# A change to a kernel

A Trainium2 kernel in Tile. Each change is traced through the code before it is run; then its result is given, and at the end why.

## The inputs

From the reference program:

~~~python
D_MODEL = 1024
BATCH = 1
SEQ = 1024
DEPTH = 1
HEAD_DIM = 64
NA_HEADS = 8
NA_WIDTH = NA_HEADS * HEAD_DIM
NA_KH = 8
NA_KW = 16
GRID_W = 64
SWA_Q_HEADS = 8
SWA_KV_HEADS = 2
SWA_WIDTH = SWA_Q_HEADS * HEAD_DIM
SWA_KV_WIDTH = SWA_KV_HEADS * HEAD_DIM
SWA_WINDOW = 128
SWA_BLOCK = 128
ROPE_THETA = 10000.0
MIX_WIDTH = NA_WIDTH + SWA_WIDTH
LN_EPS = 1e-5
MASK_VALUE = -1e30
SECTION_WIDTHS = (NA_WIDTH, NA_WIDTH, NA_WIDTH, NA_WIDTH, SWA_WIDTH, SWA_KV_WIDTH, SWA_KV_WIDTH, SWA_WIDTH)
IN_WIDTH = sum(SECTION_WIDTHS)
SPLIT_POINTS = tuple(sum(SECTION_WIDTHS[:i + 1]) for i in range(len(SECTION_WIDTHS) - 1))
DEEPNORM_ALPHA = (2.0 * DEPTH) ** 0.25
DEEPNORM_BETA = (8.0 * DEPTH) ** -0.25
kernel_name = "hymba_natten_swa_deepnorm_encoder"
_drawn_inputs = setup_inputs
def setup_inputs(seed: int = 0) -> dict:
    key = jax.random.key(seed)
    k_x, k_in, k_rpb, k_sink, k_out, k_g, k_b = jax.random.split(key, 7)
    x = jax.random.normal(k_x, (BATCH, SEQ, D_MODEL), jnp.float32)
    col_scale = jnp.concatenate([
        jnp.ones((2 * NA_WIDTH,), jnp.float32),
        jnp.full((NA_WIDTH,), DEEPNORM_BETA, jnp.float32),
        jnp.ones((NA_WIDTH + SWA_WIDTH + SWA_KV_WIDTH,), jnp.float32),
        jnp.full((SWA_KV_WIDTH,), DEEPNORM_BETA, jnp.float32),
        jnp.ones((SWA_WIDTH,), jnp.float32),
    ])
    w_in = jax.random.normal(k_in, (DEPTH, D_MODEL, IN_WIDTH), jnp.float32) * (D_MODEL ** -0.5) * col_scale
    rel_pos_bias = 0.02 * jax.random.normal(k_rpb, (DEPTH, NA_HEADS, 2 * NA_KH - 1, 2 * NA_KW - 1), jnp.float32)
    sink_logits = 0.5 * jax.random.normal(k_sink, (DEPTH, SWA_Q_HEADS), jnp.float32)
    w_out = jax.random.normal(k_out, (DEPTH, MIX_WIDTH, D_MODEL), jnp.float32) * (MIX_WIDTH ** -0.5) * DEEPNORM_BETA
    ln_gain = 1.0 + 0.02 * jax.random.normal(k_g, (DEPTH, D_MODEL), jnp.float32)
    ln_bias = 0.02 * jax.random.normal(k_b, (DEPTH, D_MODEL), jnp.float32)
    return {"x": x, "w_in": w_in, "rel_pos_bias": rel_pos_bias, "sink_logits": sink_logits,
            "w_out": w_out, "ln_gain": ln_gain, "ln_bias": ln_bias}
def setup_inputs(seed=0):
    import zlib
    import numpy as np
    out = dict(_drawn_inputs(seed))
    spreads = {}
    factors = {'rel_pos_bias': 64.0, 'sink_logits': 64.0, 'ln_gain': 7.316, 'ln_bias': 7.415}
    for name, (base, spread) in spreads.items():
        noise = np.random.default_rng([zlib.crc32(name.encode()), seed]).standard_normal(out[name].shape)
        drawn = base * np.exp(spread * noise) if base else spread * noise
        out[name] = __import__('jax').numpy.asarray(drawn.astype(out[name].dtype))
    for name, factor in factors.items():
        out[name] = (out[name] * factor).astype(out[name].dtype)
    return out
~~~

## The kernel

This version passes the check below.

~~~python
from contextlib import ExitStack
import concourse.bass as bass
import concourse.tile as tile
from concourse import mybir
from concourse.masks import make_identity
F32 = mybir.dt.float32
F32R = mybir.dt.float32r
F16 = mybir.dt.float16
I32 = mybir.dt.int32
AF = mybir.ActivationFunctionType
ALU = mybir.AluOpType
S = 1024
D = 1024
HD = 64
GW = 64
ROWS = 16
KT = D // 128
ALPHA = 2.0 ** 0.25
EPS = 1e-5
NEG = -1e30
PSCALE = 2.0 ** 14
LTT, LPP, BP, BH, BR, ND, NA, NX, F1 = 1, 5, 2, 7, 3, 1, 1, 4, 0.2
NSPLIT, NP = 4, 2
ORDER = ["zb0", "z0", "zb1", "kb", "qb0", "z1", "qb1", "zb2", "qb2", "k0", "qb3", "zb3", "q0", "k1", "q1",
         "k2", "q2", "z2", "k3", "q3", "z3"]
NPRO = 6
FILL = ORDER[NPRO:]
FILL_AT = [0, 8, 17, 25, 33, 41, 49, 57, 66, 74, 81, 89, 97, 105, 112, 120, 123, 126, 128, 131, 134]
ZTAG = {"z3": "zv", "zb3": "zc", "z2": "zs"}
X1AT = 4
VA_AT = [50, 53, 56, 59]
WO_TAG = ("wr", "wr", "wr", "wh", "wl", "wh", "wl", "wh", "wl")
M_AT = [105, 112, 115]
WO_LD = [111, 112, 113, 121, 122, 123, 129, 130, 131]
WIN0 = (0, 8, 24, 40)
WINW = (24, 32, 32, 24)
NKEY = tuple(12 * w for w in WINW)
BOFF = (0, NKEY[0], NKEY[0], NKEY[0] + NKEY[1])
BTOT = 2 * (NKEY[0] + NKEY[1] + NKEY[3])
ROPE_PERM = list(range(0, 16)) + list(range(32, 48)) + list(range(16, 32)) + list(range(48, 64))
SWAP = list(range(16, 32)) + list(range(0, 16))
def hybrid_block(ctx, tc, xT, x, wt, wv, wo, bias, sink, gain, lbias, cos, sin, bmask, out):
    nc = tc.nc
    PS = bass.MemoryType.PSUM
    const = ctx.enter_context(tc.tile_pool(name="const", bufs=1))
    big = ctx.enter_context(tc.tile_pool(name="big", bufs=32))
    wp = ctx.enter_context(tc.tile_pool(name="wp", bufs=3))
    zp = ctx.enter_context(tc.tile_pool(name="zp", bufs=1))
    dram = ctx.enter_context(tc.tile_pool(name="dram", bufs=1, space=bass.MemoryType.DRAM))
    ps2 = ctx.enter_context(tc.tile_pool(name="ps2", bufs=2, space=PS))
    ps1 = ctx.enter_context(tc.tile_pool(name="ps1", bufs=1, space=PS))
    def bank(tag):
        bufs = {"pj": 2, "s": 3, "t": 2, "ot": 1}[tag]
        return (ps1 if bufs == 1 else ps2).tile([128, 512], F32, tag=tag, name=f"ps_{tag}", bufs=bufs)
    vd = dram.tile([4, S, 256], F16, name="vd")
    vwin = [dram.tile([4, ROWS, WINW[b] * 256], F16, name=f"vwin{b}") for b in range(4)]
    def half_tile(name):
        return big.tile([128, 512], F32R, tag="big", name=name)
    xh, xl = {}, {}
    for half in range(2):
        for k in range(KT):
            xh[half, k] = half_tile(f"xh{half}{k}")
            xl[half, k] = half_tile(f"xl{half}{k}")
    zt = {}
    def zslot(name, tag="z"):
        return zp.tile([128, S], F32, tag=tag, name=name, bufs=5 if tag == "z" else 1)
    identf = const.tile([128, 128], F32, name="identf")
    make_identity(nc, identf)
    vb = zp.tile([128, 8, 2, 2, HD], F16, tag="zv", name="vb", bufs=1)
    vsc = const.tile([128, 6], F32, name="vsc")
    vsch = const.tile([128, 6], F32, name="vsch")
    bm = const.tile([128, 384], F32, name="bm")
    sk = const.tile([128, 8], F32, name="sk")
    nsk = const.tile([128, 8], F32, name="nsk")
    raws, parts, tiles = {}, {}, {}
    def stk(kind):
        if kind == "q":
            return tiles["kq"].tile([128, S], F32R, tag="qs", name="qs", bufs=4)
        return tiles["kq"].tile([128, S], F32R, tag="ks", name="ks", bufs=8)
    ENG = ("act", "dve", "pool", "sp")
    queues = {e: [] for e in ENG}
    clock = {"step": None}
    class Op:
        def __init__(self, eng, fn, deps, prio):
            self.eng, self.fn, self.deps, self.step = eng, fn, [d for d in deps if d is not None], None
            self.prio, self.born, self.lag = prio, clock["step"], 2 if eng == "sp" else 0
        def emit(self):
            self.fn()
            self.step = -1 if clock["step"] is None else clock["step"]
    def enq(eng, fn, *deps, prio=1):
        op = Op(eng, fn, deps, prio)
        if clock["step"] is None:
            op.emit()
        else:
            queues[eng].append(op)
        return op
    def pop(eng, n):
        q = queues[eng]
        ready = [op for op in q if all(d.step is not None and d.step + d.lag < clock["step"] for d in op.deps)]
        for op in sorted(ready, key=lambda op: op.prio)[:n]:
            q.remove(op)
            op.emit()
    def need(*ops):
        for op in ops:
            if op.step is None:
                need(*op.deps)
                queues[op.eng].remove(op)
                op.emit()
    NH = 2 * len(ORDER)
    def w_load(m):
        if m < NH:
            raw = wp.tile([128, 4, 128], F32, tag="wr", name=f"wr{m}", bufs=3)
            nc.sync.dma_start(raw, wt[m // 2, m % 2])
            raws[m] = raw
    def w_split(m):
        if m >= NH:
            return
        def hi():
            h = wp.tile([128, 4, 128], F32R, tag="wh", name=f"wh{m}")
            l = wp.tile([128, 4, 128], F32R, tag="wl", name=f"wl{m}")
            parts[m] = (h, l)
            nc.scalar.copy(h, raws[m])
        def lo():
            h, l = parts[m]
            nc.gpsimd.tensor_sub(l, raws.pop(m), h.bitcast(F32))
        o = enq("act", hi, load_ops.get(("w", m)))
        o = enq("pool", lo, o)
        w_ops[m] = o
        load_ops["w", m + 3] = enq("sp", lambda: w_load(m + 3), o)
    w_ops, stk_ops, load_ops = {}, {}, {}
    stks = {}
    def split_q(p, half, src, dep=None):
        sl = slice(512 * half, 512 * half + 512)
        grid = not isinstance(p, str)
        ops = []
        def aps(j):
            if ("q", p, j) not in stks:
                stks["q", p, j] = stk("q")
            t = stks["q", p, j]
            a, o = slice(64 * j, 64 * j + 64), slice(64 - 64 * j, 128 - 64 * j)
            if grid:
                hi, lo = (t[r, sl].rearrange("p (b r c) -> p r b c", b=4, r=8) for r in (a, o))
                return hi, lo, src[a].rearrange("p (r b c) -> p r b c", b=4, r=8)
            return t[a, sl], t[o, sl], src[a]
        def hi(j):
            h, l, v = aps(j)
            nc.scalar.copy(h, v)
        def lo(j):
            h, l, v = aps(j)
            nc.vector.tensor_sub(l, v, h.bitcast(F32))
        prio = 0 if dep is None else 1
        for j in range(2):
            o = enq("act", lambda j=j: hi(j), dep, prio=prio)
            ops.append(enq("dve", lambda j=j: lo(j), o, prio=prio))
        stk_ops.setdefault(p, []).extend(ops)
        return ops
    def split_k(p, half, src, dep=None):
        sl = slice(512 * half, 512 * half + 512)
        ops, dup = [], []
        def aps(j):
            if ("kh", p, j) not in stks:
                stks["kh", p, j] = stk("kh")
                stks["kl", p, j] = stk("kl")
            return (stks["kh", p, j], stks["kl", p, j],
                    slice(64 * j, 64 * j + 64), slice(64 - 64 * j, 128 - 64 * j))
        def hi(j):
            h, l, a, o = aps(j)
            nc.scalar.activation(h[a, sl], src[a], AF.Copy, scale=0.125)
        def lo(j):
            h, l, a, o = aps(j)
            nc.vector.scalar_tensor_tensor(l[a, sl], src[a], 0.125, h[a, sl].bitcast(F32),
                                           op0=ALU.mult, op1=ALU.subtract)
        def dup_(j, w):
            h, l, a, o = aps(j)
            t = (h, l)[w]
            nc.gpsimd.tensor_copy(t[o, sl], t[a, sl])
        prio = 0 if dep is None else 1
        for j in range(2):
            o1 = enq("act", lambda j=j: hi(j), dep, prio=prio)
            o2 = enq("dve", lambda j=j: lo(j), o1, prio=prio)
            ops.append(o2)
            dup.append(enq("pool", lambda j=j: dup_(j, 0), o1))
            dup.append(enq("pool", lambda j=j: dup_(j, 1), o2))
        stk_ops.setdefault(p, []).extend(dup)
        return ops
    def rope(ps, half):
        live = clock["step"] is not None
        sl = slice(512 * half, 512 * half + 512)
        eng, mul = ("pool", nc.gpsimd) if live else ("dve", nc.vector)
        raw = tiles["ap"].tile([128, 512], F32, tag="va", name="rp_raw", bufs=5)
        sw = tiles["ap"].tile([128, 512], F32, tag="va", name="rp_sw", bufs=5)
        o1 = enq("act", lambda: nc.scalar.copy(raw, ps), prio=0)
        o2 = enq("dve", lambda: nc.vector.stream_shuffle(sw, raw, SWAP), o1)
        o3 = enq(eng, lambda: mul.tensor_mul(raw, raw, tiles["cos"][:, sl]), o2)
        o4 = enq(eng, lambda: mul.tensor_mul(sw, sw, tiles["sin"][:, sl]), o2)
        o5 = enq(eng, lambda: mul.tensor_add(raw, raw, sw), o3, o4)
        return raw, o1, o5
    def evac(name, half, ps):
        sl = slice(512 * half, 512 * half + 512)
        kind = name.rstrip("0123")
        p = int(name[-1]) if name[-1].isdigit() else 0
        if kind in ("kb", "qb"):
            raw, o1, o5 = rope(ps, half)
            if kind == "kb":
                split_k("b", half, raw, o5)
            else:
                split_q(f"b{p}", half, raw, o5)
            return [o1]
        if kind == "k":
            return split_k(p, half, ps)
        if kind == "q":
            return split_q(p, half, ps)
        e = 4 + p if kind == "zb" else p
        if half == 0:
            zt[e] = zslot(f"z{e}", ZTAG.get(name, "z"))
        if name in ORDER[:3]:
            nc.scalar.activation(zt[e][:, sl], ps, AF.Silu)
            return []
        o = enq("act", lambda: nc.scalar.activation(zt[e][:, sl], ps, AF.Tanh, scale=0.5), prio=0)
        o2 = enq("dve", lambda: nc.vector.scalar_tensor_tensor(
            zt[e][:, sl], zt[e][:, sl], 1.0, ps, op0=ALU.add, op1=ALU.mult), o, prio=0)
        stk_ops.setdefault(name, []).append(o2)
        return [o2]
    def z_col(e):
        c = e if e < 4 else 4 + (e - 4) // 2
        return (vsc if e in (4, 0, 5) else vsch)[:, c:c + 1]
    groups = []
    def new_group():
        if len(groups) >= 2:
            need(*groups[-2])
        return bank("pj")
    def project(name):
        n = ORDER.index(name)
        w_split(2 * n + 2)
        for half in range(2):
            ps = new_group()
            for k in range(KT):
                if k % 4 == 0:
                    need(w_ops[2 * n + k // 4])
                h, l = parts[2 * n + k // 4]
                if half == 1 and k == 4:
                    w_split(2 * n + 3)
                for i, (a, b) in enumerate(((h, xh), (h, xl), (l, xh))):
                    nc.tensor.matmul(ps, a[:, k % 4, :], b[half, k],
                                     start=(k == 0 and i == 0), stop=(k == KT - 1 and i == 2))
                    if not (k == KT - 1 and i == 2):
                        yield
            groups.append(evac(name, half, ps))
            yield
    fill = []
    def pump_all(names):
        fill.extend(project(n) for n in names)
        pump(10 ** 6)
    def pump(n):
        while n > 0 and fill:
            try:
                next(fill[0])
                n -= 1
            except StopIteration:
                fill.pop(0)
    with ExitStack() as vctx:
        vp = vctx.enter_context(tc.tile_pool(name="vp", bufs=2))
        vw = vctx.enter_context(tc.tile_pool(name="vw", bufs=1))
        wvh, wvl = [], []
        warm = vp.tile([128, 512], F16, name="warm", bufs=1)
        nc.vector.memset(warm, 0.0)
        ps = bank("ot")
        for _ in range(6):
            nc.tensor.matmul(ps, warm[:, :128], warm, start=True, stop=True)
        def load_x(half, k, cuts=(0, 512)):
            raw = vp.tile([128, 512], F32, tag="xr", name="xraw", bufs=4)
            for a, b in zip(cuts, cuts[1:]):
                nc.sync.dma_start(raw[:, a:b], xT[half, k, :, a:b])
                yield
            for a, b in zip(cuts, cuts[1:]):
                (nc.scalar.copy if len(cuts) == 2 else nc.vector.tensor_copy)(xh[half, k][:, a:b], raw[:, a:b])
                yield
            for a, b in zip(cuts, cuts[1:]):
                nc.vector.tensor_sub(xl[half, k][:, a:b], raw[:, a:b], xh[half, k][:, a:b].bitcast(F32))
                yield
        def load_wv(k, cuts=(0, 640)):
            raw = vp.tile([128, 640], F32, tag="wvr", name="wvraw", bufs=3)
            for a, b in zip(cuts, cuts[1:]):
                nc.sync.dma_start(raw[:, a:b], wv[k, :, a:b])
                yield
            h = vw.tile([128, 640], F32R, name=f"wvh{k}")
            l = vw.tile([128, 640], F32R, name=f"wvl{k}")
            wvh.append(h)
            wvl.append(l)
            for a, b in zip(cuts, cuts[1:]):
                nc.scalar.copy(h[:, a:b], raw[:, a:b])
                yield
            for a, b in zip(cuts, cuts[1:]):
                nc.vector.tensor_sub(l[:, a:b], raw[:, a:b], h[:, a:b].bitcast(F32))
                yield
        def interleave(*gens):
            gens = list(gens)
            while gens:
                gens = [g for g in gens if next(g, g) is not g]
        def v_mms(ps, t, a, k, passes=(0, 1, 2)):
            ts = slice(128 * (t % 4), 128 * (t % 4) + 128)
            cs = slice(320 * a, 320 * a + 320)
            for i in passes:
                lh, rh = ((xh, wvh), (xl, wvh), (xh, wvl))[i]
                nc.tensor.matmul(ps[:, :320], lh[t // 4, k][:, ts], rh[k][:, cs],
                                 start=(k == 0 and i == 0), stop=(k == KT - 1 and i == 2))
        v32 = [vw.tile([128, 640], F32, name=f"v32_{t}") for t in range(8)]
        vmax = vw.tile([128, 640], F32, name="vmax")
        nc.vector.memset(vmax, 0.0)
        def v_out(ps, t, a):
            cs = slice(320 * a, 320 * a + 320)
            nc.scalar.copy(v32[t][:, cs], ps[:, :320])
            nc.vector.scalar_tensor_tensor(vmax[:, cs], v32[t][:, cs], -1.0, vmax[:, cs], op0=ALU.mult, op1=ALU.max)
            nc.vector.tensor_max(vmax[:, cs], vmax[:, cs], v32[t][:, cs])
        tags = ("pj", "pj", "s", "s", "t", "t", "s", "ot")
        banks = [bank(t) for t in tags]
        with tc.manual_schedule():
            first = load_wv(0, (0, 320, 640)), load_x(0, 0, (0, 256, 512))
            for i in (0, 1, 1):
                next(first[i])
            interleave(*first)
            interleave(load_wv(1), load_x(0, 1))
            for k in range(KT):
                if k + 2 < KT:
                    interleave(load_wv(k + 2), load_x(0, k + 2))
                if k >= X1AT:
                    interleave(load_x(1, 2 * (k - X1AT)))
                    interleave(load_x(1, 2 * (k - X1AT) + 1))
                for ps in ([0], [1], [2]) if k == 0 else ([0, 1, 2],):
                    for a in range(2):
                        for t in range(4):
                            v_mms(banks[2 * t + a], t, a, k, ps)
            for m in range(3):
                w_load(m)
            w_split(0)
            w_split(1)
            for nm, src, tag in (("cos", cos, "zc"), ("sin", sin, "zs")):
                tiles[nm] = zslot(nm, tag)
                nc.sync.dma_start(tiles[nm], src)
            nc.sync.dma_start(bm, bmask)
            nc.sync.dma_start(sk, sink)
            nc.vector.tensor_scalar_mul(nsk, sk, -1.0)
            for i in range(8):
                v_out(banks[i], i // 2, i % 2)
            for i in range(8):
                ps = bank(tags[i])
                for k in range(KT):
                    v_mms(ps, 4 + i // 2, i % 2, k)
                v_out(ps, 4 + i // 2, i % 2)
        pump_all(["zb0"])
        cm = vw.tile([128, 5], F32, name="cm")
        p2 = vw.tile([128, 5], F32, name="p2")
        ss = vw.tile([128, 2, 5], F32, name="ss")
        for i0, i1 in ((0, 4), (4, 5)):
            ps = bank("s")
            for i in range(i0, i1):
                nc.tensor.transpose(ps[:, 128 * (i - i0):128 * (i - i0) + 128], vmax[:, 128 * i:128 * i + 128], identf)
            nc.vector.tensor_reduce(cm[:, i0:i1], ps[:, :128 * (i1 - i0)].rearrange("p (i c) -> p i c", c=128),
                                    axis=mybir.AxisListType.X, op=ALU.max)
        nc.vector.tensor_scalar_max(cm, cm, 2.0 ** -100)
        nc.vector.tensor_scalar(p2.bitcast(I32), cm.bitcast(I32), 0x7F800000, None, op0=ALU.bitwise_and)
        nc.vector.tensor_scalar_mul(ss[:, 1, :], p2, 2.0 ** -14)
        nc.vector.reciprocal(ss[:, 0, :], ss[:, 1, :])
        nc.vector.tensor_scalar_mul(ss[:, 1, :], ss[:, 1, :], 1.0 / PSCALE)
        scr = vw.tile([128, 640], F32, name="scr")
        for i0, i1 in ((0, 4), (4, 5)):
            ps = bank("s")
            for i in range(i0, i1):
                nc.tensor.transpose(ps[:, 128 * (i - i0):128 * (i - i0) + 128],
                                    ss[:, 0, i:i + 1].to_broadcast([128, 128]), identf)
            nc.vector.tensor_copy(scr[:, 128 * i0:128 * i1], ps[:, :128 * (i1 - i0)])
        nc.vector.tensor_copy(vsc[:, 0:4], ss[:, 1, 0:4])
        for j in range(2):
            for d in range(2):
                nc.vector.tensor_copy(vsc[64 * d:64 * d + 64, 4 + j:5 + j], ss[64 * j:64 * j + 64, 1, 4:5])
        nc.vector.tensor_scalar_mul(vsch, vsc, 0.5)
        for t in range(8):
            vt = vp.tile([128, 10, 2, HD], F16, tag="vt", name=f"vt{t}", bufs=3)
            v3 = v32[t].rearrange("p (h e) -> p h e", e=HD)
            nc.vector.tensor_mul(v32[t], v32[t], scr)
            nc.scalar.copy(vt[:, :, 0, :], v3)
            nc.vector.tensor_sub(vt[:, :, 1, :], v3, vt[:, :, 0, :])
            nc.gpsimd.tensor_scalar_mul(vb[:, t], vt[:, 8:10], 1.0)
            nc.sync.dma_start(
                vd[:, 128 * t:128 * t + 128, :].rearrange("q p e -> p q e"),
                vt[:, 0:8].rearrange("p (q h) i e -> p q (h i e)", h=2))
        for b in range(4):
            nc.sync.dma_start(vwin[b], vd.rearrange("q (r c) e -> q r (c e)", c=GW)[
                :, :, 256 * WIN0[b]:256 * (WIN0[b] + WINW[b])])
    tiles["kq"] = ctx.enter_context(tc.tile_pool(name="kq", bufs=4, reuse_waits="tile"))
    actx = ExitStack()
    ap = actx.enter_context(tc.tile_pool(name="ap", bufs=3, reuse_waits="tile"))
    tiles["ap"] = ap
    va = {}
    def gather_v(p, b):
        w = WINW[b]
        t = ap.tile([128, 4, 256], F16, tag="va", name=f"va{p}_{b}", bufs=5)
        bulk["last"] = bulk["step"]
        nc.sync.dma_start(t[:4 * w], vwin[b][p].rearrange("(g i) (c e) -> (i c) g e", g=4, e=256))
        va[p, b] = t
    def unit_list():
        us = []
        for p in range(4):
            for j in range(2):
                for i in range(8):
                    us.append(("b", p, j, i, i % 2 == 1))
        for p in range(4):
            for j in range(2):
                for b in range(4):
                    for half in range(2):
                        us.append(("a", p, j, (b, half), half == 1))
        return us
    units = unit_list()
    split = [ap.tile([128, 3, 2, 128], F16, name=f"split{i}", bufs=1) for i in range(NSPLIT)]
    sns = [ap.tile([128, 388], F32, name=f"sn{i}", bufs=1) for i in range(2)]
    for t in split:
        nc.gpsimd.memset(t, 0.0)
    LD = 4
    bulk = {"last": None, "step": None}
    st = {}
    on = {}
    def geom(u):
        g, p, j, t, _ = u
        if g == "a":
            b, half = t
            w = WINW[b]
            return NKEY[b], [4 * w] * 3
        lo, hi = max(t - 1, 0), min(t + 2, 8)
        return 128 * (hi - lo), [128] * (hi - lo)
    def stage_load(u):
        g, p, j, t, _ = u
        n, _c = geom(u)
        if g == "a":
            b, half = t
            if half == 0 and b != 2:
                bulk["last"] = clock["step"] + 1
                bt = ap.tile([128, 2, 384], F32, tag="bs", name="bias", bufs=BR)
                o = 2 * BOFF[b]
                nc.sync.dma_start(bt[:, :, :n], bias[2 * p + j, :, o:o + 2 * n].rearrange("p (h n) -> p h n", h=2))
                st["bias"] = bt
            st[u, "b"] = st["bias"][:, half, :n]
    def stage_qk(u):
        g, p, j, t, _ = u
        n, _c = geom(u)
        ps = bank("s")
        if g == "a":
            b, half = t
            q = stks["q", p, j][:, 512 * half + 128 * b:512 * half + 128 * b + 128]
            sl = [stks[w, p, j].rearrange("p (r c) -> p r c", c=GW)[
                :, 4 * half:4 * half + 12, WIN0[b]:WIN0[b] + WINW[b]] for w in ("kh", "kl")]
            bias_t = st.pop((u, "b"))
            init = 3e38
        else:
            q = stks["q", f"b{p}", j][:, 128 * t:128 * t + 128]
            lo = max(t - 1, 0) * 128
            kv = p // 2
            sl = [stks[w, "b", kv][:, lo:lo + n] for w in ("kh", "kl")]
            bias_t = bm[:, 128 if t == 0 else 0:(128 if t == 0 else 0) + n]
            h = 2 * p + j
            init = nsk[:, h:h + 1]
        nc.tensor.matmul(ps[:, :n], q, sl[0], start=True, stop=False)
        nc.tensor.matmul(ps[:, :n], q, sl[1], start=False, stop=True)
        s0 = sns[units.index(u) % 2]
        sn = s0[:, 384 - n:]
        if g == "b" and t < 2:
            nc.vector.tensor_copy(s0[:, 384:385], nsk[:, h:h + 1])
        nm = ap.tile([128, 1], F32, tag="nm", name="nm", bufs=6)
        nc.vector.tensor_tensor_reduce(sn[:, :n], ps[:, :n], bias_t, -1.0, init,
                                       op0=ALU.add, op1=ALU.min, accum_out=nm)
        st[u, "sn"] = sn
        st[u, "ps"] = ps
        st[u, "nm"] = nm
    def stage_exp(u):
        n, _c = geom(u)
        m = n + 1 if u[0] == "b" else n
        sn, nm = st.pop((u, "sn")), st.pop((u, "nm"))
        pt = st.pop((u, "ps"))
        k = units.index(u) % 4
        if k == 0:
            st["sm"] = ap.tile([128, 4], F32, tag="sm", name="sm", bufs=4)
        sm = st["sm"]
        st[units.index(u) // 4, "sm"] = sm
        nc.scalar.activation(pt[:, :m], sn[:, :m], AF.Exp, bias=nm, scale=-1.0, accum_out=sm[:, k:k + 1])
        st[u, "p"] = pt
    def stage_tr(u):
        g, p, j, t, _ = u
        n, ch = geom(u)
        pt = st.pop((u, "p"))
        c, m = ch[0], len(ch)
        hl = split[units.index(u) % NSPLIT]
        src = pt[:, :n].rearrange("p (k c) -> p k c", c=c)
        nc.scalar.activation(hl[:, :m, 0, :c], src, AF.Copy, scale=PSCALE)
        nc.vector.scalar_tensor_tensor(hl[:, :m, 1, :c], src, PSCALE, hl[:, :m, 0, :c],
                                       op0=ALU.mult, op1=ALU.subtract)
        tr = ap.tile([128, 6, 128], F16, tag="tr", name="tr", bufs=BH)
        nc.sync.dma_start(tr[:, :2 * m, :], hl[:, :m].rearrange("p k i c -> p (k i c)"), transpose=True)
        st[u, "tr"] = tr
    def quad(q):
        g, p, j, t, _ = units[4 * q]
        return g, p, j, t // 4 if g == "b" else t[0] // 2
    def stage_pv(q):
        ps = st[q, "o"] = bank("t")
        for m in range(4):
            u = units[4 * q + m]
            g, p, j, t, _ = u
            n, ch = geom(u)
            tr = st.pop((u, "tr"))
            c = ch[0]
            mms = []
            for i in range(len(ch)):
                if g == "a":
                    b, half = t
                    v = [va[p, b][:c, i + half, 128 * j + 64 * e:128 * j + 64 * e + 64] for e in range(2)]
                else:
                    v = [vb[:, max(t - 1, 0) + i, p // 2, e, :] for e in range(2)]
                ph, pl = tr[:c, 2 * i, :], tr[:c, 2 * i + 1, :]
                mms += [(ph, v[0]), (ph, v[1]), (pl, v[0])]
            for i, (a, b_) in enumerate(mms):
                nc.tensor.matmul(ps[:, HD * m:HD * m + HD], a, b_, start=(i == 0), stop=(i == len(mms) - 1))
    def stage_on(q):
        g, p, j, h = quad(q)
        ps = st.pop((q, "o"))
        ri = ap.tile([128, 4], F32, tag="ri", name="ri", bufs=4)
        nc.vector.reciprocal(ri, st.pop((q, "sm")))
        if j == 0:
            on[g, p, h] = ap.tile([128, 4, 2, HD], F32, tag="on", name="on", bufs=2)
        nc.vector.tensor_mul(on[g, p, h][:, :, j, :], ps[:, :4 * HD].rearrange("p (m e) -> p m e", e=HD),
                             ri.unsqueeze(2).to_broadcast([128, 4, HD]))
    def stage_ot(q):
        g, p, j, h = quad(q)
        if j == 0:
            return
        need(*stk_ops.get(f"zb{p}" if g == "b" else f"z{p}", ()))
        ps = bank("ot")
        o = on.pop((g, p, h))
        for i in range(4):
            nc.tensor.transpose(ps[:, 128 * i:128 * i + 128], o[:, i].rearrange("p h e -> p (h e)"), identf)
        if g == "b":
            z = zt[4 + p][:, 512 * h:512 * h + 512]
            nc.vector.scalar_tensor_tensor(z, ps, z_col(4 + p), z, op0=ALU.mult, op1=ALU.mult)
        else:
            for i in range(2):
                b = 2 * h + i
                z = zt[p].rearrange("p (r c) -> p r c", c=GW)[:, :, 16 * b:16 * b + 16]
                src = ps[:, 256 * i:256 * i + 256].rearrange("p (r c) -> p r c", c=16)
                nc.vector.scalar_tensor_tensor(z, src, z_col(p), z, op0=ALU.mult, op1=ALU.mult)
    pump_all(ORDER[1:NPRO])
    fill.extend(project(n) for n in FILL)
    FILL_N = [48] * len(FILL) + [9] * 5
    pumped = [0]
    def pump_to(u):
        n = 0
        for k, c in enumerate(FILL_N):
            u0, u1 = FILL_AT[k], FILL_AT[k + 1]
            n += int(c * min(max((u - u0) / (u1 - u0), 0), 1))
        pump(n - pumped[0])
        pumped[0] = max(n, pumped[0])
    mh, ml = {}, {}
    EO = (4, 5, 6, 7, 0, 1, 2, 3)
    def m_alloc(e, pair):
        mh[e], ml[e] = (stk(pair) for _ in range(2))
    def m_split(e, sl, hi, lo):
        hi(mh[e][:, sl], zt[e][:, sl])
        lo(ml[e][:, sl], zt[e][:, sl], mh[e][:, sl].bitcast(F32))
    WO_SEQ = [(e, a) for a in range(2) for e in EO[:3]] + [(e, a) for e in EO[3:] for a in range(2)]
    wo_parts = {}
    wo_raw = {}
    def wo_load(n):
        if n < 16:
            raw = wp.tile([128, 512], F32, tag=WO_TAG[n % 9], name=f"wor{n}", bufs=3)
            e, a = WO_SEQ[n]
            nc.sync.dma_start(raw, wo[e, :, 512 * a:512 * a + 512])
            wo_raw[n] = raw
    wo_ops = {}
    def wo_split(n):
        def hi():
            wo_parts[n] = [half_tile(f"wo{w}{n}") for w in "hl"]
            copy = nc.vector.tensor_copy if clock["step"] is None else nc.scalar.copy
            copy(wo_parts[n][0], wo_raw[n])
        def lo():
            h, l = wo_parts[n]
            eng.tensor_sub(l, wo_raw.pop(n), h.bitcast(F32))
        eng, q = (nc.vector, "dve") if n % 3 == 2 else (nc.gpsimd, "pool")
        o = enq("act" if clock["step"] is not None else "dve", hi, load_ops.get(("wo", n)))
        o = enq(q, lo, o)
        wo_ops[n] = o
        if n >= 6:
            wo_load(n + 9)
    m_ops = {}
    def m_queue(e):
        m_alloc(e, "q" if e == 6 else "k")
        m_ops[e] = []
        for h in (slice(0, 512), slice(512, S)):
            o = enq("act", lambda h=h: nc.scalar.copy(mh[e][:, h], zt[e][:, h]))
            m_ops[e].append(enq("pool", lambda h=h: nc.gpsimd.tensor_sub(
                ml[e][:, h], zt[e][:, h], mh[e][:, h].bitcast(F32)), o))
    LT, LP = LTT, LPP
    LO = LP + 4
    NU = len(units)
    def out_mms(t, a, ps, es, c=None):
        w = 512 if c is None else 256
        o = 0 if c is None else 256 * c
        ts, cs = slice(128 * t, 128 * t + 128), slice(o, o + w)
        ps = ps[:, o:o + w]
        for e in es:
            n = WO_SEQ.index((e, a))
            if n in wo_ops:
                need(wo_ops[n], *m_ops.get(e, ()))
            woh, wol = wo_parts[n]
            for i, (lh, rh) in enumerate(((mh[e], woh), (mh[e], wol), (ml[e], woh))):
                nc.tensor.matmul(ps, lh[:, ts], rh[:, cs],
                                 start=(e == EO[0] and i == 0), stop=(e == EO[-1] and i == 2))
                yield
    obank = {}
    def out_head(t, halves, tag):
        for a in halves:
            if tag == "pj":
                obank[t, a] = new_group()
                groups.append([])
            else:
                obank[t, a] = bank(tag)
        for e in EO[:3]:
            for a in halves:
                yield from out_mms(t, a, obank[t, a], [e])
    def final():
        actx.close()
        fp = ctx.enter_context(tc.tile_pool(name="fp", bufs=2, reuse_waits="tile"))
        eps = fp.tile([128, 1], F32, name="eps", bufs=1)
        nc.vector.memset(eps, EPS)
        m_alloc(7, "k")
        m_alloc(0, "k")
        m_alloc(1, "q")
        for e in (2, 3):
            mh[e] = fp.tile([128, S], F32R, name=f"mh{e}", bufs=1)
            ml[e] = fp.tile([128, S], F32R, name=f"ml{e}", bufs=1)
        for n in range(9, 15):
            wo_load(n)
        for e in EO[3:]:
            m_split(e, slice(0, 512), nc.scalar.copy, nc.vector.tensor_sub)
            for n in (WO_SEQ.index((e, 0)), WO_SEQ.index((e, 1))):
                wo_split(n)
        for e in EO[3:]:
            m_split(e, slice(512, S), nc.scalar.copy, nc.vector.tensor_sub)
        gb, bb = zslot("gb"), zslot("bb")
        nc.sync.dma_start(gb, gain.partition_broadcast(128))
        nc.sync.dma_start(bb, lbias.partition_broadcast(128))
        xrs, stats = {}, {}
        def x_load(t):
            if t < 8:
                xrs[t] = fp.tile([128, D], F32, tag="xr", name="xr", bufs=NX)
                nc.sync.dma_start(xrs[t], x[t])
        def residual(t, a, ps, c=None):
            if a == 0:
                stats[t] = fp.tile([128, 4, 6], F32, tag="stats", name="stats")
            for k in range(2) if t == 7 and c is None else (c,):
                w = 512 if k is None else 256
                o = 0 if k is None else 256 * k
                xv = xrs[t][:, 512 * a + o:512 * a + o + w]
                nc.vector.scalar_tensor_tensor(xv, xv, ALPHA, ps[:, o:o + w], op0=ALU.mult, op1=ALU.add)
                nc.vector.bn_stats(stats[t][:, a if k is None else 2 * a + k, :], xv)
        def row_stats(t):
            mv = fp.tile([128, 2], F32, tag="mv", name="mv")
            nc.vector.bn_aggr(mv, stats[t][:, :4 if t == 7 else 2, :])
            sd = fp.tile([128, 1], F32, tag="sd", name="sd")
            nc.scalar.activation(sd, mv[:, 1:2], AF.Sqrt, bias=eps)
            return mv, sd
        def row_scale(mv, sd):
            rstd = fp.tile([128, 1], F32, tag="rstd", name="rstd")
            nc.vector.reciprocal(rstd, sd)
            nmr = fp.tile([128, 1], F32, tag="nmr", name="nmr")
            nc.vector.scalar_tensor_tensor(nmr, mv[:, 0:1], -1.0, rstd, op0=ALU.mult, op1=ALU.mult)
            return rstd, nmr
        def norm_last(t):
            ts = slice(128 * t, 128 * t + 128)
            xr = xrs[t]
            mv, sd = row_stats(t)
            h0, h1, h2 = slice(0, 448), slice(448, 736), slice(736, 1024)
            nc.vector.scalar_tensor_tensor(xr[:, h0], xr[:, h0], mv[:, 0:1], gb[:, h0], op0=ALU.subtract, op1=ALU.mult)
            rstd, nmr = row_scale(mv, sd)
            for h in (h2, h1):
                nc.scalar.activation(xr[:, h], xr[:, h], AF.Identity, bias=nmr, scale=rstd)
            nc.vector.scalar_tensor_tensor(xr[:, h0], xr[:, h0], rstd, bb[:, h0], op0=ALU.mult, op1=ALU.add)
            nc.sync.dma_start(out[ts, h0], xr[:, h0])
            for h, eng in ((h2, nc.gpsimd), (h1, nc.vector)):
                eng.tensor_mul(xr[:, h], xr[:, h], gb[:, h])
                eng.tensor_add(xr[:, h], xr[:, h], bb[:, h])
            nc.sync.dma_start(out[ts, h1], xr[:, h1])
            nc.scalar.dma_start(out[ts, h2], xr[:, h2])
        def norm(t):
            ts = slice(128 * t, 128 * t + 128)
            xr = xrs[t]
            mv, sd = row_stats(t)
            h0, h1 = slice(0, 512), slice(512, 1024)
            nc.vector.scalar_tensor_tensor(xr[:, h0], xr[:, h0], mv[:, 0:1], gb[:, h0], op0=ALU.subtract, op1=ALU.mult)
            rstd, nmr = row_scale(mv, sd)
            nc.scalar.activation(xr[:, h1], xr[:, h1], AF.Identity, bias=nmr, scale=rstd)
            nc.vector.scalar_tensor_tensor(xr[:, h0], xr[:, h0], rstd, bb[:, h0], op0=ALU.mult, op1=ALU.add)
            nc.sync.dma_start(out[ts, h0], xr[:, h0])
            nc.gpsimd.tensor_mul(xr[:, h1], xr[:, h1], gb[:, h1])
            nc.gpsimd.tensor_add(xr[:, h1], xr[:, h1], bb[:, h1])
            nc.sync.dma_start(out[ts, h1], xr[:, h1])
        for t in range(NX):
            x_load(t)
        for t, a, tag in ((1, 1, "t"), (2, 1, "t"), (3, 1, "ot")):
            obank[t, a] = bank(tag)
            list(out_mms(t, a, obank[t, a], EO[:3]))
        for e in EO[3:]:
            for t in range(4):
                for a in range(2):
                    list(out_mms(t, a, obank[t, a], [e]))
                    if e == EO[-1]:
                        residual(t, a, obank[t, a])
                        if a == 0 and t > 0:
                            norm(t - 1)
                            x_load(t - 1 + NX)
        tags = iter(("pj", "pj", "s", "s", "t", "t", "s", "ot"))
        for t in range(4, 7):
            for a in range(2):
                ps = bank(next(tags))
                list(out_mms(t, a, ps, EO))
                residual(t, a, ps)
                if a == 0:
                    norm(t - 1)
                    x_load(t - 1 + NX)
        ps = bank(next(tags))
        list(out_mms(7, 0, ps, EO))
        residual(7, 0, ps)
        norm(6)
        for c in range(2):
            ps = bank(next(tags) if c == 0 else "pj")
            list(out_mms(7, 1, ps, EO, c))
            residual(7, 1, ps, c)
        norm_last(7)
    fill.extend(out_head(t, (a,), tag) for t, a, tag in ((0, 0, "pj"), (1, 0, "pj"), (3, 0, "s"), (2, 0, "s"), (0, 1, "s")))
    clock["step"] = 0
    with tc.manual_schedule():
        for i in range(-LD, NU + LO):
            if 0 <= i + LD < NU:
                stage_load(units[i + LD])
            if i < 0:
                continue
            clock["step"] = i
            per, h = divmod(i, 16)
            bulk["step"] = i
            if i in VA_AT:
                gather_v(0, VA_AT.index(i))
            if i in WO_LD:
                n = WO_LD.index(i)
                load_ops["wo", n] = enq("sp", lambda n=n: wo_load(n))
            if i - 3 in WO_LD[:6]:
                wo_split(WO_LD.index(i - 3))
            if i in M_AT:
                m_queue(4 + M_AT.index(i))
            if bulk["last"] != i or (queues["sp"] and i - queues["sp"][0].born > 2):
                pop("sp", 1)
            if i < NU:
                u = units[i]
                if u[3] in (0, (0, 0)) and u[2] == 0:
                    need(*stk_ops[f"b{u[1]}" if u[0] == "b" else u[1]])
                stage_qk(u)
            q, m = divmod(i - LP - 3, 4)
            if m == 0 and 0 <= q - 1 < NU // 4:
                stage_ot(q - 1)
            if m == 0 and 0 <= q < NU // 4:
                stage_pv(q)
            if 0 <= i - LT < NU:
                stage_tr(units[i - LT])
            pump_to(i + F1)
            if m in (0, 2) and 0 <= q < NU // 4:
                g, p, j, h = quad(q)
                if g == "a" and j == 1 and p < 3:
                    gather_v(p + 1, 2 * h + m // 2)
            if m == 1 and 0 <= q < NU // 4:
                stage_on(q)
            pop("dve", ND if i < M_AT[1] else 2)
            if i < NU:
                stage_exp(units[i])
            pop("act", NA if i < M_AT[0] else 2)
            pop("pool", NP)
            pump_to(i + 1)
        pump(10 ** 6)
        need(*[op for q in queues.values() for op in q])
        clock["step"] = None
        final()
def _host(inputs):
    import numpy as np
    x = np.asarray(inputs["x"])[0]
    w = np.asarray(inputs["w_in"])[0]
    rpb = np.asarray(inputs["rel_pos_bias"])[0]
    arr = {}
    arr["xT"] = np.ascontiguousarray(x.T.reshape(8, 128, 2, 512).transpose(2, 0, 1, 3))
    arr["x"] = np.ascontiguousarray(x.reshape(8, 128, 1024))
    offs = np.cumsum([0, 512, 512, 512, 512, 512, 128, 128, 512])
    perm = np.array(ROPE_PERM)
    perm2 = np.concatenate([perm, 64 + perm])
    cols = {}
    for p in range(4):
        r = np.arange(128 * p, 128 * p + 128)
        cols[f"q{p}"], cols[f"k{p}"], cols[f"z{p}"] = offs[0] + r, offs[1] + r, offs[3] + r
        cols[f"qb{p}"], cols[f"zb{p}"] = offs[4] + 128 * p + perm2, offs[7] + r
    cols["kb"] = offs[5] + perm2
    idx = np.concatenate([cols[n] for n in ORDER])
    arr["wt"] = np.ascontiguousarray(w[:, idx].reshape(2, 4, 128, 21, 128).transpose(3, 0, 2, 1, 4))
    vidx = np.concatenate([offs[2] + np.arange(512), offs[6] + np.arange(128)])
    arr["wv"] = np.ascontiguousarray(w[:, vidx].reshape(8, 128, 640))
    arr["wo"] = np.ascontiguousarray(np.asarray(inputs["w_out"])[0].reshape(8, 128, 1024))
    bt = np.full((8, 128, BTOT), NEG, np.float32)
    rr, cc = np.divmod(np.arange(128), 16)
    for half in range(2):
        for b in (0, 1, 3):
            r, c = rr + 8 * half, cc + 16 * b
            kr = np.repeat(np.arange(12) + 4 * half, WINW[b])
            kc = np.tile(np.arange(WINW[b]) + WIN0[b], 12)
            r0, c0 = np.clip(r - 4, 0, 8), np.clip(c - 8, 0, 48)
            ok = ((kr[None] >= r0[:, None]) & (kr[None] < r0[:, None] + 8)
                  & (kc[None] >= c0[:, None]) & (kc[None] < c0[:, None] + 16))
            pi, ki = np.nonzero(ok)
            o = 2 * BOFF[b] + half * NKEY[b]
            bt[:, pi, o + ki] = rpb[:, kr[ki] - r[pi] + 7, kc[ki] - c[pi] + 15]
    arr["bias"] = bt
    arr["sink"] = np.ascontiguousarray(np.broadcast_to(np.asarray(inputs["sink_logits"]), (128, 8)))
    arr["gain"] = np.ascontiguousarray(np.asarray(inputs["ln_gain"])[0])
    arr["lbias"] = np.ascontiguousarray(np.asarray(inputs["ln_bias"])[0])
    inv = (10000.0 ** (-np.arange(0, 64, 2).astype(np.float64) / 64)).astype(np.float32)
    ang = np.arange(1024, dtype=np.float32)[None, :] * inv[:, None]
    c, s = np.cos(ang.astype(np.float64)), np.sin(ang.astype(np.float64))
    f = np.concatenate([np.arange(16), np.arange(16), np.arange(16, 32), np.arange(16, 32)])
    sg = np.tile(np.repeat([-1.0, 1.0], 16), 2)
    arr["cos"] = np.tile(c[f], (2, 1)).astype(np.float32)
    arr["sin"] = np.tile(s[f] * sg[:, None], (2, 1)).astype(np.float32)
    d = np.arange(384)[None, :] - 128 - np.arange(128)[:, None]
    arr["bmask"] = np.where(np.abs(d) <= 128, 0.0, NEG).astype(np.float32)
    return arr
_NAMES = ["xT", "x", "wt", "wv", "wo", "bias", "sink", "gain", "lbias", "cos", "sin", "bmask"]
def kernel(**inputs):
    import concourse.bacc as bacc
    from concourse.bass_utils import run_bass_kernel_spmd
    host = _host(inputs)
    nc = bacc.Bacc("TRN2", target_bir_lowering=False, num_devices=1)
    arrays, args = {}, []
    for name in _NAMES:
        a = host[name]
        arrays[f"in_{name}"] = a
        args.append(nc.dram_tensor(f"in_{name}", a.shape, mybir.dt.from_np(a.dtype), kind="ExternalInput").ap())
    o = nc.dram_tensor("out_0", (1024, 1024), F32, kind="ExternalOutput").ap()
    with tile.TileContext(nc, schedule_with_timeline_sim=True) as tc, ExitStack() as ctx:
        hybrid_block(ctx, tc, *args, o)
    r = run_bass_kernel_spmd(nc, [arrays], core_ids=[0])
    return r.results[0]["out_0"].reshape(1, 1024, 1024)
~~~

## The check

Each version is built for the chip and then run in the instruction-level simulator with its race detector on. The run must end, and the outputs must be finite and agree with the reference within bounds. A version can fail by a data race, a semaphore race, a deadlock, NaN or inf, wrong values, a read of memory that it has not written, or a refusal by the build. The simulator fills memory that was never written with NaN and refuses most reads of bytes that still belong to an earlier tile. Tile gives a tile its slot at its first write; tiles of one tag take their slots in the order in which the code first writes them, while other ready work may be reordered; a deadlock over slots is found when the kernel is built.

## Change 1, to the kernel above

~~~diff
--- before.py
+++ after.py
@@ -25,13 +25,14 @@
          "k2", "q2", "z2", "k3", "q3", "z3"]
 NPRO = 6
 FILL = ORDER[NPRO:]
-FILL_AT = [0, 8, 17, 25, 33, 41, 49, 57, 66, 74, 81, 89, 97, 105, 112, 120, 123, 126, 128, 131, 134]
+FILL_AT = [0, 8, 17, 25, 33, 41, 49, 57, 66, 74, 81, 89, 97, 105, 112, 121, 128, 132, 135]
 ZTAG = {"z3": "zv", "zb3": "zc", "z2": "zs"}
 X1AT = 4
 VA_AT = [50, 53, 56, 59]
 WO_TAG = ("wr", "wr", "wr", "wh", "wl", "wh", "wl", "wh", "wl")
-M_AT = [105, 112, 115]
-WO_LD = [111, 112, 113, 121, 122, 123, 129, 130, 131]
+M_AT = [105, 112, 115, 121]
+WO_AT = [115, 116, 117, 125]
+WO_LD = [106, 109, 112, 122, 129, 130, 131, 132, 133]
 WIN0 = (0, 8, 24, 40)
 WINW = (24, 32, 32, 24)
 NKEY = tuple(12 * w for w in WINW)
@@ -546,7 +547,7 @@
                 nc.vector.scalar_tensor_tensor(z, src, z_col(p), z, op0=ALU.mult, op1=ALU.mult)
     pump_all(ORDER[1:NPRO])
     fill.extend(project(n) for n in FILL)
-    FILL_N = [48] * len(FILL) + [9] * 5
+    FILL_N = [48] * len(FILL) + [18, 18, 12]
     pumped = [0]
     def pump_to(u):
         n = 0
@@ -562,7 +563,7 @@
     def m_split(e, sl, hi, lo):
         hi(mh[e][:, sl], zt[e][:, sl])
         lo(ml[e][:, sl], zt[e][:, sl], mh[e][:, sl].bitcast(F32))
-    WO_SEQ = [(e, a) for a in range(2) for e in EO[:3]] + [(e, a) for e in EO[3:] for a in range(2)]
+    WO_SEQ = [(e, a) for a in range(2) for e in EO[:4]] + [(e, a) for e in EO[4:] for a in range(2)]
     wo_parts = {}
     wo_raw = {}
     def wo_load(n):
@@ -584,7 +585,7 @@
         o = enq("act" if clock["step"] is not None else "dve", hi, load_ops.get(("wo", n)))
         o = enq(q, lo, o)
         wo_ops[n] = o
-        if n >= 6:
+        if n >= 4:
             wo_load(n + 9)
     m_ops = {}
     def m_queue(e):
@@ -612,34 +613,35 @@
                                  start=(e == EO[0] and i == 0), stop=(e == EO[-1] and i == 2))
                 yield
     obank = {}
-    def out_head(t, halves, tag):
-        for a in halves:
+    def out_head(ts, es, tag):
+        for t in ts:
             if tag == "pj":
-                obank[t, a] = new_group()
+                obank[t, 0] = new_group()
                 groups.append([])
-            else:
-                obank[t, a] = bank(tag)
-        for e in EO[:3]:
-            for a in halves:
-                yield from out_mms(t, a, obank[t, a], [e])
+            elif tag is not None:
+                obank[t, 0] = bank(tag)
+        for e in es:
+            for t in ts:
+                yield from out_mms(t, 0, obank[t, 0], [e])
     def final():
         actx.close()
         fp = ctx.enter_context(tc.tile_pool(name="fp", bufs=2, reuse_waits="tile"))
         eps = fp.tile([128, 1], F32, name="eps", bufs=1)
         nc.vector.memset(eps, EPS)
-        m_alloc(7, "k")
         m_alloc(0, "k")
         m_alloc(1, "q")
         for e in (2, 3):
             mh[e] = fp.tile([128, S], F32R, name=f"mh{e}", bufs=1)
             ml[e] = fp.tile([128, S], F32R, name=f"ml{e}", bufs=1)
-        for n in range(9, 15):
+        for n in range(9, 13):
             wo_load(n)
-        for e in EO[3:]:
+        for n in range(4, 8):
+            wo_split(n)
+        for e in EO[4:]:
             m_split(e, slice(0, 512), nc.scalar.copy, nc.vector.tensor_sub)
             for n in (WO_SEQ.index((e, 0)), WO_SEQ.index((e, 1))):
                 wo_split(n)
-        for e in EO[3:]:
+        for e in EO[4:]:
             m_split(e, slice(512, S), nc.scalar.copy, nc.vector.tensor_sub)
         gb, bb = zslot("gb"), zslot("bb")
         nc.sync.dma_start(gb, gain.partition_broadcast(128))
@@ -701,10 +703,10 @@
             nc.sync.dma_start(out[ts, h1], xr[:, h1])
         for t in range(NX):
             x_load(t)
-        for t, a, tag in ((1, 1, "t"), (2, 1, "t"), (3, 1, "ot")):
-            obank[t, a] = bank(tag)
-            list(out_mms(t, a, obank[t, a], EO[:3]))
-        for e in EO[3:]:
+        for t, tag in ((0, "s"), (1, "t"), (2, "t"), (3, "ot")):
+            obank[t, 1] = bank(tag)
+            list(out_mms(t, 1, obank[t, 1], EO[:4]))
+        for e in EO[4:]:
             for t in range(4):
                 for a in range(2):
                     list(out_mms(t, a, obank[t, a], [e]))
@@ -731,7 +733,7 @@
             list(out_mms(7, 1, ps, EO, c))
             residual(7, 1, ps, c)
         norm_last(7)
-    fill.extend(out_head(t, (a,), tag) for t, a, tag in ((0, 0, "pj"), (1, 0, "pj"), (3, 0, "s"), (2, 0, "s"), (0, 1, "s")))
+    fill.extend((out_head((0, 1), EO[:3], "pj"), out_head((2, 3), EO[:3], "s"), out_head(range(4), EO[3:4], None)))
     clock["step"] = 0
     with tc.manual_schedule():
         for i in range(-LD, NU + LO):
@@ -746,9 +748,9 @@
                 gather_v(0, VA_AT.index(i))
             if i in WO_LD:
                 n = WO_LD.index(i)
-                load_ops["wo", n] = enq("sp", lambda n=n: wo_load(n))
-            if i - 3 in WO_LD[:6]:
-                wo_split(WO_LD.index(i - 3))
+                load_ops["wo", n] = enq("sp", lambda n=n: wo_load(n), w_ops.get(NH - 3 + n))
+            if i in WO_AT:
+                wo_split(WO_AT.index(i))
             if i in M_AT:
                 m_queue(4 + M_AT.index(i))
             if bulk["last"] != i or (queues["sp"] and i - queues["sp"][0].born > 2):
~~~

### Trace

1. The hunks in order.
   - Constants: `FILL_AT` now has 19 entries. `M_AT` gains 121. `WO_AT` is new. `WO_LD` is re-timed.
   - `FILL_N` tail becomes `[18, 18, 12]`.
   - `WO_SEQ` groups `EO[:4]` per half, so weight pieces are renumbered.
   - `wo_split` chains `wo_load(n + 9)` from n = 4 (tags "wl", "wh", "wl").
   - `out_head` takes a list of row tiles, one half (a = 0) and an optional tag.
   - `final()`: no `m_alloc(7)`, loads 9..12, splits 4..7 first, `EO[4:]` for the rest.
   - `final()` opens four a = 1 banks: "s", "t", "t", "ot".
   - `fill.extend` adds three heads.
   - Loop: the `wo_load` op depends on `w_ops.get(NH - 3 + n)`; splits start at `WO_AT`.

2. Fill counts. `FILL` has 21 - 6 = 15 names, so `FILL_N` has 18 entries and `FILL_AT[k + 1]` reaches index 18, the last of 19. A projection yields 2 x 24 = 48 times. Head 1 yields 2 tiles x 3 e x 3 = 18, head 2 the same, head 3 yields 4 x 1 x 3 = 12. The counts match, and `pump(10 ** 6)` would drain any remainder.

3. Weight numbering. `EO = (4, 5, 6, 7, 0, 1, 2, 3)`. Pieces 0..3 are (4,0), (5,0), (6,0), (7,0); 4..7 are the same e with a = 1; 8..15 are e = 0..3, both halves. The heads touch only a = 0 and `EO[:4]`, hence pieces 0..3, which `WO_AT` splits at 115, 116, 117, 125. Head 1 starts at 121, when ops 0..2 exist. Head 3 starts at 132 and needs piece 3 (125) and `m_ops[7]` (121). The `need(wo_ops[n], ...)` call forces any op still queued, so `wo_parts[n]` is filled. No key is missing.

4. Is a raw weight overwritten while still wanted? Tag "wr" holds raws 0..41 in 3 slots, so wo 0, 1, 2 follow raws 39, 40, 41. The new dependency is `w_ops[39..41]`. Split 39 comes from `w_split(2 * n + 3)` with n = 18, at half 1, k = 4, about step 103; the load is queued at 106. Split 40 starts with q3 at 105; its load is queued at 109. Split 41 occurs at the 37th resume of q3: `pump_to(111)` gives int(48 x 6/7) = 41, so it is queued in step 110, before 112. All three entries exist. Raw 41 itself loads after split 38 (queued at 97, and needed for q3 from 105), so it precedes wo 0 in the tag unless the queue lags. In the lagging case q3's `need(w_ops[39])` is about 107, and load 41 was queued ahead of wo 0 in the same "sp" list, sorted stably by priority. The order holds.

5. For n = 3, `w_ops.get(42)` is None, and `enq` filters it. Piece 3 uses "wh" at 122 and follows wh39, whose last readers are q3's matmuls, finished by 112. Pieces 4 to 8 load from 129 in "wl", "wh", "wl", "wh", "wl", after z3 finished at 121. All earlier readers have been emitted.

6. Are 9..15 all loaded, and after the slot's previous reader? `final()` loads 9..12. Pieces 9, 10, 11 reuse "wr" from 0..2, split in the loop. Piece 12 reuses the "wh" slot of 3, also split in the loop, since `need(*[op for q in queues.values() for op in q])` empties the queues. Splits 4, 5, 6 load 13, 14, 15: 13 follows piece 4 in "wl", 14 follows 5 in "wh", 15 follows 6 in "wl". In each case `lo()` has already been emitted, because `clock["step"]` is None there. Split 7 onwards calls `wo_load(16+)`, a no-op. Complete, with no wait on a later instruction.

7. Do the split weights evict live x tiles? Tag "big" has 32 slots, first written as xh00, xl00, xh01, xl01 and so on; pieces 0..2 take the first six, k = 0..2 of half 0. z3 now runs from 112 to 121. At step 115, `pump_to(115.2)` has issued int(48 x 3.2/9) = 17 matmuls, covering k = 0..4 of half 0. Half 1 reads `xh[1, k]`, other tiles. The six slots have no later reader. If an `hi` overtakes an earlier `lo`, the six slots are merely permuted. Piece 3 at 125 is after z3 entirely. The 16 pieces use 32 tiles, so no second round occurs.

8. The tightest new reuse is `m_queue(7)` at 121, where `m_alloc(7, "k")` takes two "ks" slots. The sequence over 8 slots is kb 4, k0 4, k1 4, k2 4, k3 4, then m4 2 and m5 2 over k2, then m7 over k3's j = 0 pair. Units 112..119 are p = 3, j = 0; `stage_qk` reads that pair last at i = 119. Units 120..127 read the j = 1 pair. So 121 is after the last reader. If m7's first write preceded a late ml5, they would swap among free slots only. Had m7 landed on the j = 1 pair, units 122..127 would still need it; m4 and m5 use exactly four slots, so it does not. `m_alloc(0, "k")` then gets j = 1, inside `final()`. "qs" is unchanged: m6, then m1.

9. Is `zt[7]` finished by 121? Quads 12..15 belong to b, p = 3; `stage_ot(15)` runs when i - 8 = 64, at i = 72. The copy reads finished data, and `zt[7]` has no later writer. `mh[7]` and `ml[7]` are written by ScalarE copy and GpSimd subtract, SBUF only, as legal operands.

10. PSUM. Head 1 calls `new_group()` twice, each followed by `groups.append([])`, so the two calls need z3's half 0 and half 1 evacuation; both "pj" banks are then free. Head 2 opens two "s" banks at step 128: `pump_to(128.2)` adds int(18 x 0.2/4) = 0, so the first matmul is in `pump_to(129)`. Their predecessors are units 125 and 126, last read by `stage_tr` at 126 and 127. The third "s" bank opens in `final()`, after unit 127's `stage_tr` at 128. "t" is free after `stage_on(31)` at 133, "ot" after `stage_ot(31)` at 136. Eight obanks use pj 2, s 3, t 2, ot 1, all eight PSUM banks.

11. Accumulation: does start on one group clear another? The Trainium skill's PSUM page says a first matmul clears bits over its whole bank and quadrants; here each (t, a) owns a whole bank of 512 columns. Start is set at e = 4 only, stop at e = 3. Head 3 passes tag None and reuses `obank[t, 0]`, continuing with e = 7. In `final()` a = 1 gets `EO[:4]`, then both halves get `EO[4:]`. Every e appears once per bank.

12. Later banks in `final()`: "pj" waits for (0,0) and (1,0), "s" for (2,0), (3,0), (0,1), all evacuated by `residual` earlier in the code. Pools: "fp" holds the same tiles as before, and `gb` and `bb` still follow the m copies of `zt[4]` and `zt[5]`, so no space growth and no cycle.

13. Weighing: no fault was met. The riskiest access is the write of `mh[7]` into k3's j = 0 slots from step 121, closed by `stage_qk` reading that pair last at 119; next is the raw weight reuse, closed by `w_ops.get(NH - 3 + n)`. The forecast is a pass.

Verdict before the run: it passes the check (chance of passing: 91 in 100).

### Result

The version passed the check.

## Why change 1 passed

A near version deadlocked:

~~~text
DeadlockException: Deadlock detected!
Tile woh0_4644 (needed by I-4646, InstTensorCopy from kernel.py::579) is waiting for a slot of tag 'big' of pool 'big' (bufs=32); all of that tag's slots are held by xh00_80, xh01_82, xh02_84, xh03_86, xh04_88, xh05_90, xh06_92, xh07_94, xh10_96, xh11_98, xh12_100, xh13_102, xh14_104, xh15_106, xh16_108, xh17_110, xl00_81, xl01_83, xl02_85, xl03_87, xl04_89, xl05_91, xl06_93, xl07_95, xl10_97, xl11_99, xl12_101, xl13_103, xl14_105, xl15_107, xl16_109, xl17_111.
Tile ps_pj_4729 (needed by I-4730, InstMatmult from kernel.py::244) is waiting for a slot of tag 'pj' of pool 'ps2' (bufs=2); all of that tag's slots are held by ps_pj_4479, ps_pj_4598.
[cut]
~~~

From that version to this one:

~~~diff
--- before.py
+++ after.py
@@ -32,4 +32,5 @@
 WO_TAG = ("wr", "wr", "wr", "wh", "wl", "wh", "wl", "wh", "wl")
 M_AT = [105, 112, 115, 121]
+WO_AT = [115, 116, 117, 125]
 WO_LD = [106, 109, 112, 122, 129, 130, 131, 132, 133]
 WIN0 = (0, 8, 24, 40)
@@ -748,7 +749,7 @@
             if i in WO_LD:
                 n = WO_LD.index(i)
-                load_ops["wo", n] = enq("sp", lambda n=n: wo_load(n))
-            if i - 3 in WO_LD[:4]:
-                wo_split(WO_LD.index(i - 3))
+                load_ops["wo", n] = enq("sp", lambda n=n: wo_load(n), w_ops.get(NH - 3 + n))
+            if i in WO_AT:
+                wo_split(WO_AT.index(i))
             if i in M_AT:
                 m_queue(4 + M_AT.index(i))
~~~

The easiest place to break is tag "big": its 32 slots hold the x tiles, and a weight piece gets one only once an x tile has had its last reader, z3's half 0 for the first tiles. z3 starts at 112.

`WO_AT = [115, 116, 117, 125]` with `if i in WO_AT:` queues piece 0 at 115; its copy can be popped from "act" only after that step's `pump_to(i + F1)`, by which int(48 × 3.2/9) = 17 of z3's matmuls are issued; the k = 0 tiles need three.

The near version's `if i - 3 in WO_LD[:4]` gave 109, 112, 115, 125. Its message has woh0 waiting while x tiles hold every slot, and ps_pj_4729 waiting for ps_pj_4479 and ps_pj_4598. By the schedule these are likely z3's first bank and q3's two. Likely chain: woh0's copy sat on ScalarE ahead of later work; `stage_tr` on VectorE needed that work; a q3 `lo` behind it could not free the bank; z3 could not release xh00.

The rule, slots held until the last reader while an engine runs in order, comes from the message and code; the Trainium skill's PSUM page states strict FIFO for ScalarE and VectorE. The added load dependency keeps "wr" order; the message, cut, does not show it.

On a chip. No chip run of this version is shown, and a pass in the simulator leaves that open.

The trace in hindsight. Step 7 decided it: it placed the first split at 115 and counted 17 matmuls of z3, covering k = 0..4, which recounts correctly. Recounted and holding: split 39 at about 103, split 41 queued in step 110, k3's j = 0 pair last read at 119, `stage_on(31)` at 133, `stage_ot(31)` at 136. Step 13 ranked `mh[7]` and the raw reuse as riskiest; the near run shows the "big" slots to be the place that actually broke, and step 7 asked about lost data there rather than about a cycle through ScalarE. The pass settles the doubts of steps 4, 8 and 10 for the checker. No second fault was named. No step rested on left-out lines.

To carry over. When an early copy into a recycled slot is moved in a hand-ordered schedule, check that the old tile's last reader is already issued, and that this reader's own bank does not wait for work behind the copy on the same engine.
